# Tidy-up of constants, scratch views and names across the attention and expert halves

A Trainium2 kernel in raw Bass, reviewed for correctness before it was run.

## The reference

~~~python
import math
import jax, jax.numpy as jnp
from jax import lax
import numpy as np
D_MODEL = 1024
BATCH = 1
SEQ = 1024
DEPTH = 1
HEAD_DIM = 64
SWA_Q_HEADS = 8
SWA_KV_HEADS = 2
SWA_GROUP = SWA_Q_HEADS // SWA_KV_HEADS
WINDOW = 128
SWA_BLOCK = 128
DIFF_HEADS = 4
DIFF_QBLOCK = 128
ROPE_THETA = 10000.0
N_EXPERTS = 32
TOP_K = 4
D_FF = D_MODEL
SWIGLU_LIMIT = 7.0
SWIGLU_ALPHA = 1.702
MOE_BLOCK = 128
RMS_EPS = 1e-5
SWA_Q_W = SWA_Q_HEADS * HEAD_DIM
SWA_KV_W = SWA_KV_HEADS * HEAD_DIM
DIFF_QK_W = DIFF_HEADS * 2 * HEAD_DIM
DIFF_V_W = DIFF_HEADS * 2 * HEAD_DIM
IN_SPLITS = (SWA_Q_W, SWA_KV_W, SWA_KV_W, DIFF_QK_W, DIFF_QK_W, DIFF_V_W, D_MODEL, D_MODEL)
IN_WIDTH = sum(IN_SPLITS)
kernel_name = "hybrid_swa_sink_diffattn_gated_moe"
def rms_norm(x, g):
    xf = x.astype(jnp.float32)
    y = xf * lax.rsqrt(jnp.mean(xf * xf, axis=-1, keepdims=True) + RMS_EPS)
    return (y * g.astype(jnp.float32)).astype(x.dtype)
def rope_tables(seq, dim):
    pos = jnp.arange(seq, dtype=jnp.float32)
    inv_freq = ROPE_THETA ** (-jnp.arange(0, dim, 2, dtype=jnp.float32) / dim)
    ang = pos[:, None] * inv_freq[None, :]
    return jnp.cos(ang), jnp.sin(ang)
def apply_rope(x, cos, sin):
    x1, x2 = jnp.split(x.astype(jnp.float32), 2, axis=-1)
    c = cos[None, :, None, :]
    s = sin[None, :, None, :]
    return jnp.concatenate([x1 * c - x2 * s, x2 * c + x1 * s], axis=-1).astype(x.dtype)
def sliding_window_attention(q, k, v, sinks):
    B, S = q.shape[0], q.shape[1]
    nb = S // SWA_BLOCK
    qb = q.reshape(B, nb, SWA_BLOCK, SWA_KV_HEADS, SWA_GROUP, HEAD_DIM)
    kb = k.reshape(B, nb, SWA_BLOCK, SWA_KV_HEADS, HEAD_DIM)
    vb = v.reshape(B, nb, SWA_BLOCK, SWA_KV_HEADS, HEAD_DIM)
    def with_prev(t):
        prev = jnp.pad(t[:, :-1], ((0, 0), (1, 0), (0, 0), (0, 0), (0, 0)))
        return jnp.concatenate([prev, t], axis=2)
    kc, vc = with_prev(kb), with_prev(vb)
    s = jnp.einsum('bnqhgd,bnkhd->bnhgqk', qb, kc).astype(jnp.float32) * (HEAD_DIM ** -0.5)
    qi = jnp.arange(SWA_BLOCK)[:, None] + SWA_BLOCK
    kj = jnp.arange(2 * SWA_BLOCK)[None, :]
    band = (kj <= qi) & (qi - kj < WINDOW)
    has_prev = (jnp.arange(nb)[:, None, None] > 0) | (kj[None] >= SWA_BLOCK)
    mask = band[None] & has_prev
    s = jnp.where(mask[None, :, None, None], s, -jnp.inf)
    sink = sinks.astype(jnp.float32).reshape(SWA_KV_HEADS, SWA_GROUP)
    sink_b = jnp.broadcast_to(sink[None, None, :, :, None, None], s.shape[:-1] + (1,))
    p = jax.nn.softmax(jnp.concatenate([s, sink_b], axis=-1), axis=-1)[..., :-1]
    o = jnp.einsum('bnhgqk,bnkhd->bnqhgd', p.astype(v.dtype), vc)
    return o.reshape(B, S, SWA_Q_W)
def diff_attention(q, k, v, lam):
    B, S = q.shape[0], q.shape[1]
    nb = S // DIFF_QBLOCK
    kpos = jnp.arange(S)
    scale = HEAD_DIM ** -0.5
    def block(i):
        start = i * DIFF_QBLOCK
        qi = lax.dynamic_slice_in_dim(q, start, DIFF_QBLOCK, axis=1)
        s = jnp.einsum('bqhcd,bkhcd->bhcqk', qi, k).astype(jnp.float32) * scale
        qpos = start + jnp.arange(DIFF_QBLOCK)
        causal = kpos[None, :] <= qpos[:, None]
        p = jax.nn.softmax(jnp.where(causal, s, -jnp.inf), axis=-1)
        a = p[:, :, 0] - lam * p[:, :, 1]
        return jnp.einsum('bhqk,bkhe->bqhe', a.astype(v.dtype), v)
    o = lax.map(block, jnp.arange(nb))
    return o.transpose(1, 0, 2, 3, 4).reshape(B, S, DIFF_HEADS, 2 * HEAD_DIM)
def moe_ffn(x, router_w, router_b, w1, b1, w2, b2):
    B, S, D = x.shape
    N = B * S
    xf = x.reshape(N, D)
    logits = (xf @ router_w + router_b).astype(jnp.float32)
    top_vals, top_idx = lax.top_k(logits, TOP_K)
    gates = jax.nn.softmax(top_vals, axis=-1)
    A = N * TOP_K
    flat_e = top_idx.reshape(A).astype(jnp.int32)
    flat_tok = jnp.arange(A, dtype=jnp.int32) // TOP_K
    flat_w = gates.reshape(A)
    order = jnp.argsort(flat_e, stable=True)
    se, stok, sw = flat_e[order], flat_tok[order], flat_w[order]
    counts = jnp.bincount(flat_e, length=N_EXPERTS).astype(jnp.int32)
    padded = (counts + MOE_BLOCK - 1) // MOE_BLOCK * MOE_BLOCK
    grp_start = jnp.cumsum(counts) - counts
    pad_end = jnp.cumsum(padded)
    pad_start = pad_end - padded
    dest = pad_start[se] + jnp.arange(A, dtype=jnp.int32) - grp_start[se]
    n_rows = (-(-A // MOE_BLOCK) + N_EXPERTS) * MOE_BLOCK
    n_blocks = n_rows // MOE_BLOCK
    row_tok = jnp.zeros((n_rows,), jnp.int32).at[dest].set(stok)
    row_w = jnp.zeros((n_rows,), jnp.float32).at[dest].set(sw)
    block_start = jnp.arange(n_blocks, dtype=jnp.int32) * MOE_BLOCK
    block_e = jnp.minimum(jnp.searchsorted(pad_end, block_start, side='right'), N_EXPERTS - 1)
    xb = xf[row_tok].reshape(n_blocks, MOE_BLOCK, D)
    def expert_block(args):
        xblk, e = args
        h = xblk @ w1[e] + b1[e]
        g, u = jnp.split(h, 2, axis=-1)
        g = jnp.minimum(g, SWIGLU_LIMIT)
        u = jnp.clip(u, -SWIGLU_LIMIT, SWIGLU_LIMIT)
        act = g * jax.nn.sigmoid(SWIGLU_ALPHA * g) * (u + 1.0)
        return act @ w2[e] + b2[e]
    yb = lax.map(expert_block, (xb, block_e)).reshape(n_rows, D)
    y = jnp.zeros((N, D), yb.dtype).at[row_tok].add(yb * row_w[:, None].astype(yb.dtype))
    return y.reshape(B, S, D).astype(x.dtype)
def setup_inputs(seed: int = 0) -> dict:
    key = jax.random.key(seed)
    ks = jax.random.split(key, 22)
    n = lambda k, shape, s: jax.random.normal(k, shape, jnp.float32) * s
    L, D, E, F = DEPTH, D_MODEL, N_EXPERTS, D_FF
    return {
        "x": n(ks[0], (BATCH, SEQ, D), 1.0),
        "attn_norm_g": 1.0 + n(ks[1], (L, D), 0.01),
        "w_in": n(ks[2], (L, D, IN_WIDTH), D ** -0.5),
        "b_in": n(ks[3], (L, IN_WIDTH), 0.02),
        "swa_sinks": n(ks[4], (L, SWA_Q_HEADS), 0.5),
        "diff_lambda_q1": n(ks[5], (L, HEAD_DIM), 0.1),
        "diff_lambda_k1": n(ks[6], (L, HEAD_DIM), 0.1),
        "diff_lambda_q2": n(ks[7], (L, HEAD_DIM), 0.1),
        "diff_lambda_k2": n(ks[8], (L, HEAD_DIM), 0.1),
        "diff_subln_g": 1.0 + n(ks[9], (L, 2 * HEAD_DIM), 0.01),
        "w_swa_out": n(ks[10], (L, SWA_Q_W, D), SWA_Q_W ** -0.5),
        "w_diff_out": n(ks[11], (L, DIFF_V_W, D), DIFF_V_W ** -0.5),
        "w_o": n(ks[12], (L, D, D), D ** -0.5),
        "ffn_norm_g": 1.0 + n(ks[13], (L, D), 0.01),
        "router_w": n(ks[14], (L, D, E), D ** -0.5),
        "router_b": n(ks[15], (L, E), 0.01),
        "w1": n(ks[16], (L, E, D, 2 * F), D ** -0.5),
        "b1": n(ks[17], (L, E, 2 * F), 0.01),
        "w2": n(ks[18], (L, E, F, D), F ** -0.5),
        "b2": n(ks[19], (L, E, D), 0.01),
        "final_norm_g": 1.0 + n(ks[20], (D,), 0.01),
    }
def reference(x, attn_norm_g, w_in, b_in, swa_sinks, diff_lambda_q1, diff_lambda_k1,
              diff_lambda_q2, diff_lambda_k2, diff_subln_g, w_swa_out, w_diff_out, w_o,
              ffn_norm_g, router_w, router_b, w1, b1, w2, b2, final_norm_g):
    B, S = x.shape[0], x.shape[1]
    cos, sin = rope_tables(S, HEAD_DIM)
    split_at = [int(i) for i in np.cumsum(IN_SPLITS)[:-1]]
    f32 = jnp.float32
    for l in range(DEPTH):
        h = rms_norm(x, attn_norm_g[l])
        proj = h @ w_in[l] + b_in[l]
        qa, ka, va, qb, kb, vb, ga, gb = jnp.split(proj, split_at, axis=-1)
        qa = apply_rope(qa.reshape(B, S, SWA_Q_HEADS, HEAD_DIM), cos, sin)
        ka = apply_rope(ka.reshape(B, S, SWA_KV_HEADS, HEAD_DIM), cos, sin)
        va = va.reshape(B, S, SWA_KV_HEADS, HEAD_DIM)
        ya = sliding_window_attention(qa, ka, va, swa_sinks[l]) @ w_swa_out[l]
        qb = apply_rope(qb.reshape(B, S, 2 * DIFF_HEADS, HEAD_DIM), cos, sin).reshape(B, S, DIFF_HEADS, 2, HEAD_DIM)
        kb = apply_rope(kb.reshape(B, S, 2 * DIFF_HEADS, HEAD_DIM), cos, sin).reshape(B, S, DIFF_HEADS, 2, HEAD_DIM)
        vb = vb.reshape(B, S, DIFF_HEADS, 2 * HEAD_DIM)
        lam_init = 0.8 - 0.6 * math.exp(-0.3 * l)
        lam = (jnp.exp(jnp.sum(diff_lambda_q1[l].astype(f32) * diff_lambda_k1[l].astype(f32)))
               - jnp.exp(jnp.sum(diff_lambda_q2[l].astype(f32) * diff_lambda_k2[l].astype(f32)))
               + lam_init)
        ob = rms_norm(diff_attention(qb, kb, vb, lam), diff_subln_g[l]) * (1.0 - lam_init)
        yb = ob.reshape(B, S, DIFF_V_W) @ w_diff_out[l]
        mixed = jax.nn.sigmoid(ga) * ya + jax.nn.sigmoid(gb) * yb
        x = x + mixed @ w_o[l]
        x = x + moe_ffn(rms_norm(x, ffn_norm_g[l]), router_w[l], router_b[l], w1[l], b1[l], w2[l], b2[l])
    return rms_norm(x, final_norm_g)
_drawn_inputs = setup_inputs
def setup_inputs(seed=0):
    import zlib
    import numpy as np
    out = dict(_drawn_inputs(seed))
    spreads = {}
    factors = {'swa_sinks': 7.391,
     'diff_lambda_q1': 29.08,
     'diff_subln_g': 7.894,
     'b1': 8.0,
     'b2': 46.537,
     'final_norm_g': 200.0,
     'ffn_norm_g': 2.922,
     'router_b': 8.872}
    for name, (base, spread) in spreads.items():
        noise = np.random.default_rng([zlib.crc32(name.encode()), seed]).standard_normal(out[name].shape)
        drawn = base * np.exp(spread * noise) if base else spread * noise
        out[name] = __import__('jax').numpy.asarray(drawn.astype(out[name].dtype))
    for name, factor in factors.items():
        out[name] = (out[name] * factor).astype(out[name].dtype)
    return out
~~~

## The kernel before

This version passed the check below.

Parts that the change does not touch are left out, as marked.

~~~python
import numpy as np
from contextlib import ExitStack
import concourse.bass as bass
from concourse import mybir
F32 = mybir.dt.float32
BF16 = mybir.dt.bfloat16
I32 = mybir.dt.int32
U32 = mybir.dt.uint32
ALU = mybir.AluOpType
ACT = mybir.ActivationFunctionType
AX = mybir.AxisListType
P = 128
D = 1024
S = 1024
NT = S // P
KD = D // P
HD = 64
SWA_HEADS, SWA_KV = 8, 2
DIFF_HEADS = 4
NEXP, TOPK = 32, 4
FF = 1024
EPS = 1e-5
ATT_SCALE = HD ** -0.5
LAM_INIT = 0.8 - 0.6
NEG = -1.0e30
C_QA, C_KA, C_VA, C_QB, C_KB, C_VB, C_GA, C_GB, C_END = 0, 512, 640, 768, 1280, 1792, 2304, 3328, 4352
NCAT = C_GA
CHUNKS = [(C_QA, 512), (C_KA, 256), (C_QB, 512), (C_KB, 512), (C_VB, 512)]
TURNED_CHUNKS = 4
UNITS = [(kind, i, j) for i in range(NT) for j in range(4) for kind in ("swa", "diff")]
NU = len(UNITS)
def shape_constants():
    q, k = np.arange(P)[:, None], np.arange(P)[None, :]
    ident = np.eye(P, dtype=np.float32)
    causal = np.where(k <= q, 0.0, NEG).astype(np.float32)
    before = np.where(k > q, 0.0, NEG).astype(np.float32)
    pos = np.arange(S, dtype=np.float32)
    inv = np.float32(10000.0) ** (-np.arange(0, HD, 2, dtype=np.float32) / np.float32(HD))
# ... lines 39 to 41 left out
    sin = np.concatenate([-s, s], 1).reshape(NT, P, HD).transpose(1, 0, 2).reshape(P, NT * HD)
    return np.ascontiguousarray(np.concatenate([ident, before, causal], 1)), np.ascontiguousarray(np.concatenate([cos, sin], 1))
def units_before(kind, u):
    return sum(1 for x in UNITS[:u] if x[0] == kind)
def keys_of(unit):
    kind, i, _ = unit
    if kind == "diff":
        return list(range(i + 1))
    return [i - 1, i] if i else [0]
def program(nc, a):
    with ExitStack() as kept:
        tabs_s = kept.enter_context(nc.sbuf_tensor("tabs_s", [P, 3 * P], F32))
        reg_h = kept.enter_context(nc.sbuf_tensor("reg_h", [P, 8192], F32))
        reg_r = kept.enter_context(nc.sbuf_tensor("reg_r", [P, 3 * 8192], F32))
        x_back = kept.enter_context(nc.semaphore("x_back"))
        attention_half(nc, a, tabs_s, reg_h, reg_r, x_back)
        expert_half(nc, a, tabs_s, reg_h, reg_r, x_back)
def attention_half(nc, a, tabs_s, reg_h, reg_r, x_back):
    tabs, rope = shape_constants()
# ... lines 61 to 63 left out
    with ctx:
        def sb(name, shape, dt=F32):
            return ctx.enter_context(nc.sbuf_tensor(name, shape, dt))
        def sem(name):
            return ctx.enter_context(nc.semaphore(name))
        pair = [ctx.enter_context(nc.psum_tensor(f"pair{i}", [P, 1024], F32)) for i in range(2)]
        bank = [pair[i // 2][:, 512 * (i % 2):512 * (i % 2 + 1)] for i in range(4)]
        bank += [ctx.enter_context(nc.psum_tensor(f"bank{i}", [P, 512], F32))[:, :] for i in range(4, 8)]
        ident, causal, band = tabs_s[:, 0:P], tabs_s[:, 2 * P:3 * P], tabs_s[:, P:3 * P]
        small = sb("small", [P, 256])
        eps_c = small[:, 0:1]
        ss1, rms1, rstd1 = small[:, 8:16], small[:, 16:24], small[:, 24:32]
        lam_s, lam_e, neg_lam = small[:, 32:34], small[:, 34:36], small[:, 36:37]
# ... lines 77 to 94 left out
        reg_g = sb("reg_g", [P, 2048])
        hT = reg_h[:, :].rearrange("p (k n) -> p k n", k=KD)
        x2 = reg_h[:, :].rearrange("p (t n) -> p t n", t=NT)
        qaT = reg_qa[:, :].rearrange("p (j n) -> p j n", j=4)
        qbT = reg_qb[:, :].rearrange("p (j n) -> p j n", j=4)
# ... lines 100 to 118 left out
        ring = [reg_ka[:, 0:1024], reg_ka[:, 1024:2048], reg_g[:, 0:1024], reg_g[:, 1024:2048]]
        sg = [[early[:, (2 * b + c) * 512:(2 * b + c + 1) * 512] for c in range(2)] for b in range(2)]
        first_in, rope_in, late_in = sem("first_in"), sem("rope_in"), sem("late_in")
        x_in = [sem("x_in0"), sem("x_in1")]
# ... lines 123 to 141 left out
        N_FIRST, N_ROPE, N_LATE = 2 * 16, 2 * 16, 10 * 16
        NPROJ = len(CHUNKS) * NT
        block = ctx.enter_context(nc.Block())
        @block.sync
        def _(sp):
# ... lines 147 to 150 left out
            def load_chunk(c):
                at, n = CHUNKS[c]
                if c >= 2:
                    sp.wait_ge(proj_done, NT * (c - 1))
                sp.dma_start(wch[c % 2][:, 0:8 * n].rearrange("p (k n) -> p k n", k=KD),
                             w_in_d[:, :, at:at + n]).then_inc(w_in_s[c % 2], 16)
            load_chunk(0)
            for t in range(2, NT):
# ... lines 159 to 167 left out
            sp.dma_start(sinks, a["swa_sinks"][0].partition_broadcast(P)).then_inc(late_in, 16)
            with nc.allow_non_contiguous_dma(reason="2048 gate biases, one for a partition"):
                for n in range(4):
                    sp.dma_start(gate_bias[:, 4 * n:4 * n + 4],
                                 a["b_in"][0, C_GA + 512 * n:C_GA + 512 * (n + 1)].rearrange("(k p) -> p k", p=P)).then_inc(late_in, 16)
            for c in range(2, len(CHUNKS)):
                load_chunk(c)
# ... lines 175 to 198 left out
        def _(act):
            def norm_rms(t):
                act.wait_ge(x_in[t % 2], 16 * (t // 2 + 1))
                act.activation(junk, xin[t % 2], ACT.Square, accum_out=ss1[:, t:t + 1])
                act.drain()
                act.activation(rms1[:, t:t + 1], ss1[:, t:t + 1], ACT.Sqrt, bias=eps_c, scale=1.0 / D).then_inc(rms_ready, 1)
            def store_h(t):
                act.wait_ge(h_turned, 2 * t + 1)
# ... lines 207 to 257 left out
            act.wait_ge(o_taken, NU)
            act.activation(rmsb, ssb, ACT.Sqrt, bias=eps_c, scale=1.0 / (2 * HD)).then_inc(subln_rms, 1)
            for i in range(NT):
                act.wait_ge(o_turned, 2 * i + 1)
# ... lines 262 to 271 left out
        def _(dve):
            dve.memset(eps_c, EPS).then_inc(lam_dot, 1)
            def norm(t):
                dve.wait_ge(rms_ready, t + 1)
# ... lines 276 to 285 left out
            def bias_and_rope(n):
# ... lines 287 to 292 left out
                if c == 4:
                    dve.tensor_tensor(vb[:, t, :], b[:, :], bias_b[:, at:at + w], ALU.add).then_inc(proj_taken, 1)
                    return
                w = P if c == 1 else 512
                if c == 1:
                    dve.tensor_tensor(va[:, t, :], b[:, P:2 * P], bias_b[:, at + P:at + 2 * P], ALU.add)
                x = biased[n % 2]
                dve.tensor_tensor(x[:, 0:w], b[:, 0:w], bias_b[:, at:at + w], ALU.add).then_inc(proj_taken, 1)
                dve.drain()
                heads = w // HD
# ... lines 303 to 432 left out
            for m in range(2 * KD):
# ... lines 434 to 439 left out
                dve.drain()
                dve.tensor_tensor(mixT[:, d, half * 512:(half + 1) * 512], sg[m % 2][0], sg[m % 2][1], ALU.add).then_inc(mix_done, 1)
        @block.tensor
        def _(pe):
# ... lines 444 to 467 left out
            def turn_rope(n):
                c, t = divmod(n, NT)
                if c >= TURNED_CHUNKS:
                    return
                pe.wait_ge(rope_ready, n + 1)
                if n >= 2:
# ... lines 474 to 501 left out
            def turn_p(u):
# ... lines 503 to 510 left out
                tiles = [(c, m) for c in range(2) for m in range(n)] if kind == "swa" else [(0, m) for m in range(n)]
                for at, (c, m) in enumerate(tiles):
                    ins = pe.transpose(bank[4 + at // 4][:, (at % 4) * P:(at % 4 + 1) * P],
                                       probs[u % 2][c][:, m * P:(m + 1) * P], ident)
                    if at == len(tiles) - 1:
                        ins.then_inc(p_turned, 1 if at > 3 else 2)
                    elif at == 3:
                        ins.then_inc(p_turned, 1)
            def product(u):
# ... lines 520 to 528 left out
                if kind == "swa":
                    for c in range(2):
                        for m, kt in enumerate(keys):
                            at = c * len(keys) + m
                            ins = pe.matmul(o[:, c * HD:(c + 1) * HD], pT[u % 2][:, at * P:(at + 1) * P],
                                            va[:, kt, c * HD:(c + 1) * HD], start=(m == 0), stop=(m == len(keys) - 1))
                else:
# ... lines 536 to 578 left out
                for br in range(2):
                    if m >= 2:
                        pe.wait_ge(mix_done, m - 1)
                    oT = (qaT, qbT)[br]
                    for j in range(4):
                        ins = pe.matmul(bank[2 + br + 2 * (m % 2)], w_sd[:, br, j, d * P:(d + 1) * P], oT[:, j, tok],
                                        start=(j == 0), stop=(j == 3))
                    ins.then_inc(y_ready, 1)
            pe.wait_ge(wo_in, 16)
CAP = 384
CT = CAP // P
VARIANTS = [96] + list(range(128, CAP + 1, 16))
EXTRA = NEXP + (S * TOPK) // (CAP + 1)
NLIST = 48
CANDS = 2 * NEXP
ROWS = S + CAP
PIECES = 4
PC = FF // PIECES
SWIGLU_LIMIT, SWIGLU_ALPHA = 7.0, 1.702
def expert_constants():
    p = np.arange(P)
    f = np.zeros((P, 640), np.float32)
    f[:, 0:CAP] = np.arange(CAP)[None, :]
    f[:, 384:387] = S + p[:, None] + P * np.arange(CT)[None, :]
    f[:CANDS, 387] = CAP * (1 + p[:CANDS] // NEXP)
    f[:CANDS, 388] = p[:CANDS] % NEXP
    f[:, 389] = 1.0
# ... lines 606 to 614 left out
    b[:, 304] = 1.0
    return f, b
def expert_half(nc, a, tabs_s, reg_h, reg_r, x_back):
    fc, bc = expert_constants()
# ... lines 619 to 621 left out
    xn_d = nc.dram_tensor("xn_rows", [ROWS, D], F32, kind="Internal").ap()
    acc_d = nc.dram_tensor("acc_rows", [ROWS, D], F32, kind="Internal").ap()
    with ExitStack() as ctx:
        def sb(name, shape, dt=F32):
            return ctx.enter_context(nc.sbuf_tensor(name, shape, dt))
        def sem(name):
            return ctx.enter_context(nc.semaphore(name))
        bank = [ctx.enter_context(nc.psum_tensor(f"xbank{i}", [P, 512], F32)) for i in range(8)]
        x2 = reg_h[:, :].rearrange("p (t n) -> p t n", t=NT)
        w1r = reg_r[:, 0:16384].rearrange("p (q k h c) -> p q k h c", q=PIECES, k=KD, h=2)
        w2r = reg_r[:, 16384:].rearrange("p (q k c) -> p q k c", q=PIECES, k=KD)
        mixT = reg_r[:, 8192:16384].rearrange("p (k n) -> p k n", k=KD)
        wo_s = reg_r[:, 16384:].rearrange("p (k n) -> p k n", k=KD)
        xg = sb("xg", [P, CT, D])
        xT = sb("xT", [P, KD, CAP])
        actT = sb("actT", [P, KD, CAP])
        yT = sb("yT", [P, KD, CAP])
        yrow = sb("yrow", [P, CT, D])
        b1T = sb("b1T", [P, NEXP, 2 * KD])
        rankm = sb("rankm", [P, NEXP, NT])
        gparts = sb("gparts", [P, NEXP, NT, 3], BF16)
        fcs = sb("fcs", [P, 640])
        bcs = sb("bcs", [P, 305], BF16)
        lists = sb("lists", [P, 3, NLIST])
        listi = sb("listi", [P, 3, NLIST], I32)
        nitem = sb("nitem", [P, 1], I32)
        sm = sb("sm", [P, 512])
        onehot = sb("onehot", [P, NT, CAP], BF16)
        at = 0
        gl = [reg_h[:, at + n * CAP:at + (n + 1) * CAP] for n in range(2)]
        ul = [reg_h[:, at + (2 + n) * CAP:at + (3 + n) * CAP] for n in range(2)]
        sg = [reg_h[:, at + (4 + n) * CAP:at + (5 + n) * CAP] for n in range(2)]
        xgf, xTf, actf, yTf, yrf = (v[:, :, :].rearrange("p a b -> p (a b)") for v in (xg, xT, actT, yT, yrow))
        xn = [xgf[:, 0:D], xgf[:, D:2 * D]]
        g2_b = xgf[:, 2 * D:3 * D]
        xnT = [xTf[:, n * D:(n + 1) * D].rearrange("p (k s) -> p k s", k=KD) for n in range(2)]
        junk = xTf[:, 2 * D:3 * D]
        b1n = actf[0:NEXP, 0:2 * FF]
        rw = actf[:, 2 * FF:2 * FF + 256].rearrange("p (k e) -> p k e", k=KD)
        rb_b = actf[:, 2 * FF + 256:2 * FF + 288]
        b2n = yTf[0:NEXP, 0:D]
        gT = yTf[0:NEXP, D:2 * D]
        zero = yTf[:, 2 * D:3 * D]
        lg = yrf[:, 0:256].rearrange("p (t e) -> p t e", t=NT)
        gates = yrf[:, 256:512].rearrange("p (t e) -> p t e", t=NT)
        hot = yrf[:, 512:640].rearrange("p (k e) -> p k e", k=TOPK)
        maskf = yrf[:, 640:896].rearrange("p (t e) -> p t e", t=NT)
        maskb = yrf[:, 896:1152].bitcast(BF16).rearrange("p (t e) -> p t e", t=NT)
# ... lines 670 to 673 left out
        iota_e = fcs[:, 0:NEXP]
        iota_s = fcs[:, 0:CAP]
        unused_row = fcs[:, 384:387]
        cand_first, cand_exp = fcs[0:CANDS, 387:388], fcs[0:CANDS, 388:389]
# ... lines 678 to 681 left out
        one_b = bcs[:, 304:305]
        eps_c = sm[:, 0:1]
        ss2, rms2, rstd2 = sm[:, 8:16], sm[:, 16:24], sm[:, 24:32]
        top = sm[:, 32:96].rearrange("p (t k) -> p t k", t=NT)
        topi = sm[:, 96:160].bitcast(U32).rearrange("p (t k) -> p t k", t=NT)
        topf = sm[:, 160:192].rearrange("p (t k) -> p t k", t=NT)
        ex = sm[:, 192:224].rearrange("p (t k) -> p t k", t=NT)
        ntop, exs, rexs = sm[:, 224:232], sm[:, 232:240], sm[:, 240:248]
        cand_n, cand_flag, cand_pos = sm[0:CANDS, 248:249], sm[0:CANDS, 249:250], sm[0:CANDS, 250:251]
        rk, rk0, basec = sm[:, 256:264], sm[:, 264:272], sm[:, 272:273]
        b1c = sm[:, 280:296]
        idxa, gatea = sm[:, 344:347].bitcast(I32), sm[:, 348:351]
        idxf, padf = sm[:, 320:323], sm[:, 324:327]
        idxg, gateg = sm[:, 328:331].bitcast(I32), sm[:, 332:335]
        idxs, gates_s = sm[:, 336:339].bitcast(I32), sm[:, 340:343]
        ss3, rms3, rstd3 = sm[:, 352:360], sm[:, 360:368], sm[:, 368:376]
        spare = sm[0:1, 384:400]
        route_in, xn_out, acc_out, zero_out = sem("route_in"), [sem("xn_out0"), sem("xn_out1")], sem("acc_out"), sem("zero_out")
        setup, order_in = sem("setup"), sem("order_in")
        rms2_ready, xn_ready, xn_turned, xnT_act, xnT_dve = (sem(n) for n in ("rms2_ready", "xn_ready", "xn_turned", "xnT_act", "xnT_dve"))
        logits_done, logits_taken, top_ready, ex_ready, mask_ready = (sem(n) for n in ("logits_done", "logits_taken", "top_ready", "ex_ready", "mask_ready"))
        count_done, flag_ready, pos_done, cand_ready, list_done, list_ready = (
            sem(n) for n in ("count_done", "flag_ready", "pos_done", "cand_ready", "list_done", "list_ready"))
        gt_done, gt_taken, b2_done, acc_ready = (sem(n) for n in ("gt_done", "gt_taken", "b2_done", "acc_ready"))
        b1_turned, b1_taken = sem("b1_turned"), sem("b1_taken")
        w1_in = [sem(f"w1_in{q}") for q in range(PIECES)]
        w2_in = [sem(f"w2_in{q}") for q in range(PIECES)]
        o_proj, x2_done = sem("o_proj"), sem("x2_done")
        hot_ready, slots_done, slots_ready = sem("hot_ready"), sem("slots_done"), sem("slots_ready")
        rows_in, waits_taken = sem("rows_in"), sem("waits_taken")
        x_turned, xT_act, xT_dve = sem("x_turned"), sem("xT_act"), sem("xT_dve")
# ... lines 713 to 719 left out
        fin_g, fin_junk = yTf[:, 0:D], yrf[:, 0:D]
        def by_slots(eng, count, body):
            def choose(vs):
                if len(vs) == 1:
                    body(vs[0])
                    return
                half = (len(vs) + 1) // 2
                with eng.If(count <= vs[half - 1]):
                    choose(vs[:half])
                with eng.Else():
                    choose(vs[half:])
            choose(VARIANTS)
        def by_tiles(eng, count, body):
            with eng.If(count <= P):
                body(1)
            with eng.Else():
                with eng.If(count <= 2 * P):
                    body(2)
                with eng.Else():
                    body(3)
        def item(eng, what, i):
            return eng.value_load(listi[0:1, what, bass.ds(i, 1)], min_val=0, max_val=(NEXP - 1, CAP)[what])
        def items(eng):
            eng.wait_ge(list_ready, 1)
            return eng.value_load(nitem[0:1, 0:1], min_val=NEXP, max_val=EXTRA)
        w1_d = a["w1"][0].rearrange("e (k p) (h q c) -> e q p k h c", p=P, h=2, q=PIECES)
        w2_d = a["w2"][0].rearrange("e (k p) (q c) -> e q p k c", p=P, q=PIECES)
        fin_d = a["out"][0].rearrange("(t p) n -> t p n", p=P)
        block = ctx.enter_context(nc.Block())
        @block.sync
        def _(sp):
            sp.dma_start(fcs[:, :], fc_d).then_inc(route_in, 16)
            sp.dma_start(g2_b, a["ffn_norm_g"][0].partition_broadcast(P)).then_inc(route_in, 16)
            sp.dma_start(rw, a["router_w"][0].rearrange("(k p) e -> p k e", p=P)).then_inc(route_in, 16)
            sp.dma_start(rb_b, a["router_b"][0].partition_broadcast(P)).then_inc(route_in, 16)
            sp.dma_start(b1n, a["b1"][0]).then_inc(route_in, 16)
            sp.dma_start(b2n, a["b2"][0]).then_inc(route_in, 16)
            sp.wait_ge(setup, 2)
            for m in range(CT):
                sp.dma_start(xn_d[S + m * P:S + (m + 1) * P, :], zero).then_inc(zero_out, 16)
                sp.dma_start(acc_d[S + m * P:S + (m + 1) * P, :], zero).then_inc(zero_out, 16)
            def first_piece(q):
                for half in range(2):
                    sp.dma_start(w1r[:, q, :, half, :], w1_d[0, q, :, :, half, :]).then_inc(w1_in[q], 16)
            for q in range(PIECES // 2):
                first_piece(q)
            for t in range(NT):
                sp.wait_ge(xn_ready, t + 1)
                sp.dma_start(xn_d[t * P:(t + 1) * P, :], xn[t % 2]).then_inc(xn_out[t % 2], 16)
            sp.wait_ge(o_proj, 2 * NT)
            for q in range(PIECES // 2, PIECES):
                first_piece(q)
            for q in range(PIECES):
                sp.dma_start(w2r[:, q, :, :], w2_d[0, q]).then_inc(w2_in[q], 16)
            for t in range(NT):
                sp.wait_ge(acc_ready, 2 * (t + 1))
                sp.dma_start(acc_d[t * P:(t + 1) * P, :], x2[:, t, :]).then_inc(acc_out, 16)
            n_items = items(sp)
            with sp.Fori(0, EXTRA - 1) as i:
                with sp.If(i + 1 < n_items):
                    e = item(sp, 0, i + 1)
                    for q in range(PIECES):
                        sp.wait_ge(up_done, i * KD + (q + 1) * (KD // PIECES))
                        for half in range(2):
                            sp.dma_start(w1r[:, q, :, half, :],
                                         w1_d[bass.ds(e, 1), q, :, :, half, :].rearrange("o p k c -> (o p) k c")).then_inc(w1_in[q], 16)
                    for q in range(PIECES):
                        sp.wait_ge(down_done, i * KD + (q + 1) * (KD // PIECES))
                        sp.dma_start(w2r[:, q, :, :], w2_d[bass.ds(e, 1), q].rearrange("o p k c -> (o p) k c")).then_inc(w2_in[q], 16)
            sp.wait_ge(rows_added, n_items * (16 * CT) + 16)
            sp.dma_start(fin_g, a["final_norm_g"].partition_broadcast(P)).then_inc(f_g, 16)
# ... lines 791 to 797 left out
        def _(pool):
            pool.dma_start(bcs[:, :], bc_d).then_inc(order_in, 16)
            def take_waits(before):
                pool.wait_ge(waits_taken, before)
                pool.tensor_tensor(spare[:, 8:9], fcs[0:1, 0:1], fcs[0:1, 1:2], ALU.add).then_inc(waits_taken, 1)
            pool.memset(spare[:, 8:9], 0.0).then_inc(waits_taken, 1)
            def gather(i_next, n):
                def rows(tiles):
                    pool.wait_ge(slots_ready, i_next + 1)
                    if not (isinstance(i_next, int) and i_next == 0):
                        pool.wait_ge(x_turned, CT * 2 * i_next)
                        take_waits(2 * i_next - 2 if isinstance(i_next, bass.RuntimeValue) else 1)
                    for m in range(tiles):
                        pool.indirect_dma_start(out=xg[:, m, :], out_offset=None, in_=xn_d,
                                                in_offset=bass.IndirectOffsetOnAxis(ap=idxg[:, m:m + 1].bitcast(U32), axis=0)).then_inc(rows_in, 16)
                    for m in range(tiles, CT):
                        pool.dma_start(spare[:, m:m + 1], fcs[0:1, m:m + 1]).then_inc(rows_in, 16)
                by_tiles(pool, n, rows)
            def scatter(i, n):
                def rows(tiles):
                    pool.wait_ge(sslots_ready, i + 1)
                    pool.wait_ge(yrow_act, CT * (i + 1) + 1)
                    pool.wait_ge(yrow_dve, CT * (i + 1) + 1)
                    take_waits(2 * i + 3)
                    for m in range(tiles):
                        pool.indirect_dma_start(out=acc_d, out_offset=bass.IndirectOffsetOnAxis(ap=idxs[:, m:m + 1].bitcast(U32), axis=0),
                                                in_=yrow[:, m, :], in_offset=None, compute_op=ALU.add).then_inc(rows_added, 16)
                    for m in range(tiles, CT):
                        pool.dma_start(spare[:, 4 + m:5 + m], fcs[0:1, m:m + 1]).then_inc(rows_added, 16)
                by_tiles(pool, n, rows)
            n_items = items(pool)
            for n in range(2):
                pool.wait_ge(xn_out[n], 16 * NT // 2)
            pool.wait_ge(zero_out, 32 * CT)
            pool.dma_start(spare[:, 9:10], fcs[0:1, 0:1]).then_inc(rows_added, 16)
            gather(0, item(pool, 1, 0))
            gather(1, item(pool, 1, 1))
            pool.wait_ge(acc_out, 16 * NT)
            with pool.Fori(0, EXTRA) as i:
                with pool.If(i < n_items):
                    n_now, n_next = item(pool, 1, i), item(pool, 1, i + 2)
                    gather(i + 2, n_next)
                    scatter(i, n_now)
        @block.scalar
        def _(act):
            act.wait_ge(setup, 1)
            def norm_rms(t):
                act.wait_ge(x2_done, 2 * (t + 1))
                act.activation(junk, x2[:, t, :], ACT.Square, accum_out=ss2[:, t:t + 1])
                act.drain()
                act.activation(rms2[:, t:t + 1], ss2[:, t:t + 1], ACT.Sqrt, bias=eps_c, scale=1.0 / D).then_inc(rms2_ready, 1)
            def store_xn(t):
                act.wait_ge(xn_turned, 2 * t + 1)
                if t >= 2:
                    act.wait_ge(logits_done, t - 1)
                act.activation(xnT[t % 2][:, 0:4, :], bank[4 + 2 * (t % 2)][:, :].rearrange("p (k n) -> p k n", k=4), ACT.Copy).then_inc(xnT_act, 1)
            for t in range(NT + 4):
                if t >= 4:
                    act.wait_ge(top_ready, t - 3)
                    act.activation(ex[:, t - 4, :], top[:, t - 4, 0:TOPK], ACT.Exp, bias=ntop[:, t - 4:t - 3],
                                   accum_out=exs[:, t - 4:t - 3]).then_inc(ex_ready, 1)
                if t < NT:
# ... lines 860 to 873 left out
            def sigmoids(i, n):
                def body(nv):
                    for f in range(KD):
                        act.wait_ge(gate_ready, i * KD + (f + 1))
                        act.activation(sg[f % 2][:, 0:nv], gl[f % 2][:, 0:nv], ACT.Sigmoid, scale=SWIGLU_ALPHA).then_inc(sig_ready, 1)
                by_slots(act, n, body)
            def store_y(i, n):
                def body(nv):
                    if nv <= P:
                        act.sem_inc(down_taken, KD)
                        return
                    for d in range(KD):
                        act.wait_ge(down_done, i * KD + (d + 1))
                        act.activation(yT[:, d, 0:nv], bank[4 + d % 2][:, 0:nv], ACT.Copy).then_inc(down_taken, 1)
                by_slots(act, n, body)
            def weigh_y(i, n):
                def tiles(nt):
                    act.wait_ge(sslots_ready, i + 1)
                    if nt == 1:
                        act.wait_ge(down_done, i * KD + KD // 2)
                        act.activation(yrow[:, 0, 0:512], bank[4][:, :], ACT.Copy, scale=gates_s[:, 0:1]).then_inc(yrow_act, CT)
                        return
                    for m in range(nt):
                        act.wait_ge(y_turned, i * 2 * CT + (2 * m + 1))
                        act.activation(yrow[:, m, 0:512], bank[(6, 4, 6)[m]][:, :], ACT.Copy, scale=gates_s[:, m:m + 1]).then_inc(yrow_act, 1 + (CT - nt) * (m == nt - 1))
                by_tiles(act, n, tiles)
            n_items = items(act)
            act.sem_inc(yrow_act, 1)
            turn_x(0, item(act, 1, 0))
            with act.Fori(0, EXTRA) as i:
                with act.If(i < n_items):
                    n_now, n_next = item(act, 1, i), item(act, 1, i + 1)
                    sigmoids(i, n_now)
                    turn_x(i + 1, n_next)
                    store_y(i, n_now)
                    weigh_y(i, n_now)
            for t in range(NT):
                act.wait_ge(f_in[t], 16)
                act.activation(fin_junk, fin[t], ACT.Square, accum_out=ss3[:, t:t + 1])
                act.drain()
                act.activation(rms3[:, t:t + 1], ss3[:, t:t + 1], ACT.Sqrt, bias=eps_c, scale=1.0 / D).then_inc(f_rms, 1)
        @block.vector
        def _(dve):
            dve.memset(eps_c, EPS).then_inc(setup, 1)
            dve.memset(zero, 0.0).then_inc(setup, 1)
            def residual(t):
                if t == 0:
                    dve.wait_ge(x_back, 16)
                for half in range(2):
                    v = x2[:, t, half * 512:(half + 1) * 512]
                    dve.wait_ge(o_proj, 2 * t + half + 1)
                    dve.tensor_tensor(v, v, bank[2 + half][:, :], ALU.add).then_inc(x2_done, 1)
            def norm(t):
                if t == 0:
                    dve.wait_ge(route_in, 6 * 16)
                    dve.wait_ge(order_in, 16)
                dve.wait_ge(rms2_ready, t + 1)
                dve.reciprocal(rstd2[:, t:t + 1], rms2[:, t:t + 1])
# ... lines 932 to 942 left out
            def best(t):
# ... lines 944 to 950 left out
                dve.drain()
                dve.tensor_copy(topf[:, t, :], topi[:, t, 0:TOPK]).then_inc(top_ready, 1)
            def gate(t):
                dve.wait_ge(ex_ready, t + 1)
                dve.reciprocal(rexs[:, t:t + 1], exs[:, t:t + 1])
                dve.drain()
                dve.tensor_scalar(ex[:, t, :], ex[:, t, :], rexs[:, t:t + 1], None, ALU.mult)
                for k in range(TOPK):
                    dve.tensor_scalar(hot[:, k, :], iota_e, topf[:, t, k:k + 1], None, ALU.is_equal)
                dve.drain()
                dve.tensor_tensor(maskf[:, t, :], hot[:, 0, :], hot[:, 1, :], ALU.add)
                dve.tensor_scalar(gates[:, t, :], hot[:, 0, :], ex[:, t, 0:1], None, ALU.mult)
                for k in range(1, TOPK):
                    dve.drain()
                    if k >= 2:
# ... lines 966 to 1007 left out
            dve.tensor_copy(lists[:, 0, 0:NEXP], iota_e)
            dve.tensor_scalar(lists[:, 1, 0:NEXP], bank[2][:, 256:256 + NEXP], float(CAP), None, ALU.min)
            dve.tensor_copy(cand_n, bank[2][0:CANDS, 300:301])
            dve.drain()
            dve.tensor_tensor(cand_flag, cand_n, cand_first, ALU.is_gt)
            dve.tensor_scalar(cand_v[0:CANDS, 0, :], ones_f[0:CANDS, :], cand_exp, None, ALU.mult)
            dve.tensor_scalar(cand_v[0:CANDS, 2, :], ones_f[0:CANDS, :], cand_first, None, ALU.mult)
            dve.tensor_scalar(cand_n, cand_n, cand_first, float(CAP), ALU.subtract, ALU.min)
            dve.drain()
            dve.tensor_scalar(cand_v[0:CANDS, 1, :], ones_f[0:CANDS, :], cand_n, None, ALU.mult).then_inc(flag_ready, 1)
            add_b2(range(0, 2))
            dve.wait_ge(pos_done, 1)
            dve.tensor_copy(cand_pos, bank[0][0:CANDS, 0:1])
            dve.tensor_scalar(nitem[:, :], bank[0][:, 1:2], float(NEXP), None, ALU.add)
            dve.drain()
            dve.tensor_scalar(cand_hot[0:CANDS, :], iota_e[0:CANDS, 0:NLIST - NEXP], cand_pos, cand_flag, ALU.is_equal, ALU.mult).then_inc(cand_ready, 1)
# ... lines 1024 to 1062 left out
            def swiglu(i, n):
                def body(nv):
                    for f in range(KD):
                        b = 2 * (f % 2)
                        g, u, s = gl[f % 2][:, 0:nv], ul[f % 2][:, 0:nv], sg[f % 2][:, 0:nv]
                        dve.wait_ge(up_done, i * KD + (f + 1))
                        dve.tensor_scalar(g, bank[b][:, 0:nv], b1c[:, f:f + 1], SWIGLU_LIMIT, ALU.add, ALU.min).then_inc(gate_ready, 1)
# ... lines 1070 to 1078 left out
            def weigh_y(i, n):
                def tiles(nt):
                    if nt == 1:
                        dve.wait_ge(down_done, (i + 1) * KD)
                        dve.tensor_scalar(yrow[:, 0, 512:1024], bank[5][:, :], gates_s[:, 0:1], None, ALU.mult).then_inc(yrow_dve, CT)
                        return
                    for m in range(nt):
                        dve.wait_ge(y_turned, i * 2 * CT + (2 * m + 2))
# ... lines 1087 to 1107 left out
            pass_on()
            slots(1)
            add_b2(range(10, 2 * NT))
            turn_x(0, item(dve, 1, 0))
            dve.wait_ge(zero_out, 32 * CT)
            dve.memset(yT[:, :, :], 0.0)
            dve.memset(actT[:, :, VARIANTS[0]:P], 0.0)
            read_slots(1)
            slots(2)
            dve.wait_ge(b1_taken, 1)
            bias(0)
            dve.wait_ge(acc_out, 16 * NT)
            with dve.Fori(0, EXTRA) as i:
                with dve.If(i < n_items):
                    n_now, n_next = item(dve, 1, i), item(dve, 1, i + 1)
                    swiglu(i, n_now)
                    keep_slots(i)
                    pass_on()
                    read_slots(i + 2)
                    turn_x(i + 1, n_next)
                    bias(i + 1)
                    slots(i + 3)
                    weigh_y(i, n_now)
            dve.wait_ge(f_g, 16)
            for t in range(NT):
# ... lines 1133 to 1138 left out
        def _(pe):
# ... lines 1140 to 1148 left out
            def logits(t):
                if t == 0:
                    pe.wait_ge(route_in, 6 * 16)
                    pe.wait_ge(order_in, 16)
                pe.wait_ge(xnT_act, t + 1)
                pe.wait_ge(xnT_dve, t + 1)
# ... lines 1155 to 1245 left out
            def down(i, n):
                def body(nv):
                    if nv <= P:
                        for q in range(PIECES):
# ... lines 1250 to 1257 left out
                            ins.then_inc(down_done, KD // PIECES)
                        return
                    for d in range(KD):
                        q, c = divmod(d * P, PC)
# ... lines 1262 to 1273 left out
            def turn_y(i, n):
                def tiles(nt):
                    if nt == 1:
                        pe.sem_inc(y_turned, 2 * CT)
                        return
                    pe.wait_ge(down_taken, (i + 1) * KD)
                    pe.wait_ge(xT_act, (i + 2) * CT)
# ... lines 1281 to 1289 left out
                by_tiles(pe, n, tiles)
            n_items = items(pe)
            b2_product(range(4, 6))
            slots(0)
            b2_product(range(6, 2 * NT))
            pe.wait_ge(slots_ready, 1)
            slots(1)
            pe.wait_ge(acc_ready, 2 * NT)
            turn_x(0, item(pe, 1, 0))
            reg_now, reg_next, reg_after = (pe.alloc_register(n) for n in ("tokens_now", "tokens_next", "tokens_after"))
            pe.reg_load(reg_now, listi[0:1, 1, 0:1])
            pe.reg_load(reg_next, listi[0:1, 1, 1:2])
            with pe.Fori(0, EXTRA) as i:
                with pe.If(i < n_items):
                    n_now, n_next = pe.snap(reg_now), pe.snap(reg_next)
                    up(i, n_now)
                    pe.reg_load(reg_after, listi[0:1, 1, bass.ds(i + 2, 1)])
                    pe.wait_ge(yrow_act, i * CT + 1)
                    pe.wait_ge(yrow_dve, i * CT + 1)
                    slots(i + 2)
                    turn_x(i + 1, n_next)
                    down(i, n_now)
                    turn_y(i, n_now)
                    pe.reg_mov(reg_now, reg_next)
                    pe.reg_mov(reg_next, reg_after)
_INS = ["x", "attn_norm_g", "w_in", "b_in", "swa_sinks", "diff_lambda_q1", "diff_lambda_k1", "diff_lambda_q2", "diff_lambda_k2",
        "diff_subln_g", "w_swa_out", "w_diff_out", "w_o", "ffn_norm_g", "router_w", "router_b", "w1", "b1", "w2", "b2", "final_norm_g"]
def kernel(**inputs):
    import concourse.bacc as bacc
    from concourse.bass_utils import run_bass_kernel_spmd
    nc = bacc.Bacc("TRN2", target_bir_lowering=False, num_devices=1)
    arrays, args = {}, {}
    for name in _INS:
        v = np.ascontiguousarray(inputs[name])
        arrays[f"in_{name}"] = v
        args[name] = nc.dram_tensor(f"in_{name}", v.shape, mybir.dt.from_np(v.dtype), kind="ExternalInput").ap()
    args["out"] = nc.dram_tensor("out_rows", (1, S, D), F32, kind="ExternalOutput").ap()
    program(nc, args)
    r = run_bass_kernel_spmd(nc, [arrays], core_ids=[0])
    return r.results[0]["out_rows"]
~~~

## The change

The edit is meant to leave the instruction stream as it was and make the source easier to read. Constants with no user (`SWA_HEADS`, `SWA_KV`, `DIFF_HEADS`, `C_VA`, `C_END`) are dropped. `EXTRA` becomes `MAX_ITEMS`, and the semaphore `setup` becomes `consts_ready`. The three pairs of SwiGLU scratch views are built by one nested comprehension in place of three lines with a fixed base of zero.

~~~diff
--- before.py
+++ after.py
@@ -14,17 +14,15 @@
 S = 1024
 NT = S // P
 KD = D // P
 HD = 64
-SWA_HEADS, SWA_KV = 8, 2
-DIFF_HEADS = 4
 NEXP, TOPK = 32, 4
 FF = 1024
 EPS = 1e-5
 ATT_SCALE = HD ** -0.5
 LAM_INIT = 0.8 - 0.6
 NEG = -1.0e30
-C_QA, C_KA, C_VA, C_QB, C_KB, C_VB, C_GA, C_GB, C_END = 0, 512, 640, 768, 1280, 1792, 2304, 3328, 4352
+C_QA, C_KA, C_QB, C_KB, C_VB, C_GA, C_GB = 0, 512, 768, 1280, 1792, 2304, 3328
 NCAT = C_GA
 CHUNKS = [(C_QA, 512), (C_KA, 256), (C_QB, 512), (C_KB, 512), (C_VB, 512)]
 TURNED_CHUNKS = 4
 UNITS = [(kind, i, j) for i in range(NT) for j in range(4) for kind in ("swa", "diff")]
@@ -587,9 +585,9 @@
             pe.wait_ge(wo_in, 16)
 CAP = 384
 CT = CAP // P
 VARIANTS = [96] + list(range(128, CAP + 1, 16))
-EXTRA = NEXP + (S * TOPK) // (CAP + 1)
+MAX_ITEMS = NEXP + (S * TOPK) // (CAP + 1)
 NLIST = 48
 CANDS = 2 * NEXP
 ROWS = S + CAP
 PIECES = 4
@@ -646,12 +644,9 @@
         listi = sb("listi", [P, 3, NLIST], I32)
         nitem = sb("nitem", [P, 1], I32)
         sm = sb("sm", [P, 512])
         onehot = sb("onehot", [P, NT, CAP], BF16)
-        at = 0
-        gl = [reg_h[:, at + n * CAP:at + (n + 1) * CAP] for n in range(2)]
-        ul = [reg_h[:, at + (2 + n) * CAP:at + (3 + n) * CAP] for n in range(2)]
-        sg = [reg_h[:, at + (4 + n) * CAP:at + (5 + n) * CAP] for n in range(2)]
+        gl, ul, sg = ([reg_h[:, (2 * v + n) * CAP:(2 * v + n + 1) * CAP] for n in range(2)] for v in range(3))
         xgf, xTf, actf, yTf, yrf = (v[:, :, :].rearrange("p a b -> p (a b)") for v in (xg, xT, actT, yT, yrow))
         xn = [xgf[:, 0:D], xgf[:, D:2 * D]]
         g2_b = xgf[:, 2 * D:3 * D]
         xnT = [xTf[:, n * D:(n + 1) * D].rearrange("p (k s) -> p k s", k=KD) for n in range(2)]
@@ -696,9 +691,9 @@
         idxs, gates_s = sm[:, 336:339].bitcast(I32), sm[:, 340:343]
         ss3, rms3, rstd3 = sm[:, 352:360], sm[:, 360:368], sm[:, 368:376]
         spare = sm[0:1, 384:400]
         route_in, xn_out, acc_out, zero_out = sem("route_in"), [sem("xn_out0"), sem("xn_out1")], sem("acc_out"), sem("zero_out")
-        setup, order_in = sem("setup"), sem("order_in")
+        consts_ready, order_in = sem("consts_ready"), sem("order_in")
         rms2_ready, xn_ready, xn_turned, xnT_act, xnT_dve = (sem(n) for n in ("rms2_ready", "xn_ready", "xn_turned", "xnT_act", "xnT_dve"))
         logits_done, logits_taken, top_ready, ex_ready, mask_ready = (sem(n) for n in ("logits_done", "logits_taken", "top_ready", "ex_ready", "mask_ready"))
         count_done, flag_ready, pos_done, cand_ready, list_done, list_ready = (
             sem(n) for n in ("count_done", "flag_ready", "pos_done", "cand_ready", "list_done", "list_ready"))
@@ -740,9 +735,9 @@
         def item(eng, what, i):
             return eng.value_load(listi[0:1, what, bass.ds(i, 1)], min_val=0, max_val=(NEXP - 1, CAP)[what])
         def items(eng):
             eng.wait_ge(list_ready, 1)
-            return eng.value_load(nitem[0:1, 0:1], min_val=NEXP, max_val=EXTRA)
+            return eng.value_load(nitem[0:1, 0:1], min_val=NEXP, max_val=MAX_ITEMS)
         w1_d = a["w1"][0].rearrange("e (k p) (h q c) -> e q p k h c", p=P, h=2, q=PIECES)
         w2_d = a["w2"][0].rearrange("e (k p) (q c) -> e q p k c", p=P, q=PIECES)
         fin_d = a["out"][0].rearrange("(t p) n -> t p n", p=P)
         block = ctx.enter_context(nc.Block())
@@ -753,9 +748,9 @@
             sp.dma_start(rw, a["router_w"][0].rearrange("(k p) e -> p k e", p=P)).then_inc(route_in, 16)
             sp.dma_start(rb_b, a["router_b"][0].partition_broadcast(P)).then_inc(route_in, 16)
             sp.dma_start(b1n, a["b1"][0]).then_inc(route_in, 16)
             sp.dma_start(b2n, a["b2"][0]).then_inc(route_in, 16)
-            sp.wait_ge(setup, 2)
+            sp.wait_ge(consts_ready, 2)
             for m in range(CT):
                 sp.dma_start(xn_d[S + m * P:S + (m + 1) * P, :], zero).then_inc(zero_out, 16)
                 sp.dma_start(acc_d[S + m * P:S + (m + 1) * P, :], zero).then_inc(zero_out, 16)
             def first_piece(q):
@@ -774,9 +769,9 @@
             for t in range(NT):
                 sp.wait_ge(acc_ready, 2 * (t + 1))
                 sp.dma_start(acc_d[t * P:(t + 1) * P, :], x2[:, t, :]).then_inc(acc_out, 16)
             n_items = items(sp)
-            with sp.Fori(0, EXTRA - 1) as i:
+            with sp.Fori(0, MAX_ITEMS - 1) as i:
                 with sp.If(i + 1 < n_items):
                     e = item(sp, 0, i + 1)
                     for q in range(PIECES):
                         sp.wait_ge(up_done, i * KD + (q + 1) * (KD // PIECES))
@@ -832,16 +827,16 @@
             pool.dma_start(spare[:, 9:10], fcs[0:1, 0:1]).then_inc(rows_added, 16)
             gather(0, item(pool, 1, 0))
             gather(1, item(pool, 1, 1))
             pool.wait_ge(acc_out, 16 * NT)
-            with pool.Fori(0, EXTRA) as i:
+            with pool.Fori(0, MAX_ITEMS) as i:
                 with pool.If(i < n_items):
                     n_now, n_next = item(pool, 1, i), item(pool, 1, i + 2)
                     gather(i + 2, n_next)
                     scatter(i, n_now)
         @block.scalar
         def _(act):
-            act.wait_ge(setup, 1)
+            act.wait_ge(consts_ready, 1)
             def norm_rms(t):
                 act.wait_ge(x2_done, 2 * (t + 1))
                 act.activation(junk, x2[:, t, :], ACT.Square, accum_out=ss2[:, t:t + 1])
                 act.drain()
@@ -899,9 +894,9 @@
                 by_tiles(act, n, tiles)
             n_items = items(act)
             act.sem_inc(yrow_act, 1)
             turn_x(0, item(act, 1, 0))
-            with act.Fori(0, EXTRA) as i:
+            with act.Fori(0, MAX_ITEMS) as i:
                 with act.If(i < n_items):
                     n_now, n_next = item(act, 1, i), item(act, 1, i + 1)
                     sigmoids(i, n_now)
                     turn_x(i + 1, n_next)
@@ -913,10 +908,10 @@
                 act.drain()
                 act.activation(rms3[:, t:t + 1], ss3[:, t:t + 1], ACT.Sqrt, bias=eps_c, scale=1.0 / D).then_inc(f_rms, 1)
         @block.vector
         def _(dve):
-            dve.memset(eps_c, EPS).then_inc(setup, 1)
-            dve.memset(zero, 0.0).then_inc(setup, 1)
+            dve.memset(eps_c, EPS).then_inc(consts_ready, 1)
+            dve.memset(zero, 0.0).then_inc(consts_ready, 1)
             def residual(t):
                 if t == 0:
                     dve.wait_ge(x_back, 16)
                 for half in range(2):
@@ -1116,9 +1111,9 @@
             slots(2)
             dve.wait_ge(b1_taken, 1)
             bias(0)
             dve.wait_ge(acc_out, 16 * NT)
-            with dve.Fori(0, EXTRA) as i:
+            with dve.Fori(0, MAX_ITEMS) as i:
                 with dve.If(i < n_items):
                     n_now, n_next = item(dve, 1, i), item(dve, 1, i + 1)
                     swiglu(i, n_now)
                     keep_slots(i)
@@ -1298,9 +1293,9 @@
             turn_x(0, item(pe, 1, 0))
             reg_now, reg_next, reg_after = (pe.alloc_register(n) for n in ("tokens_now", "tokens_next", "tokens_after"))
             pe.reg_load(reg_now, listi[0:1, 1, 0:1])
             pe.reg_load(reg_next, listi[0:1, 1, 1:2])
-            with pe.Fori(0, EXTRA) as i:
+            with pe.Fori(0, MAX_ITEMS) as i:
                 with pe.If(i < n_items):
                     n_now, n_next = pe.snap(reg_now), pe.snap(reg_next)
                     up(i, n_now)
                     pe.reg_load(reg_after, listi[0:1, 1, bass.ds(i + 2, 1)])
~~~

## The check

The check is the build for the chip, then a run in the instruction-level simulator with its race detector on. The run must end, and the outputs must be finite and agree with the reference within bounds. The ways it can end:

A. it passes
B. a data race: two accesses to the same memory (SBUF, PSUM or DRAM) that nothing orders, a PSUM bank conflict among them
C. a semaphore race: a wait that different increments can meet, or an increment or clear that is not ordered with a wait and can change what the wait sees
D. deadlock or hang: instructions wait on each other for ever, whether the build finds the cycle, the simulator stops, or the run times out
E. NaN or inf turns up in an output or on the way
F. wrong values: finite, but they differ from the reference by more than the check allows
G. a read of memory that was never written or still holds another tile's data, or an access out of bounds
H. the build refuses the kernel: no space, an operand or instruction that the hardware rules do not allow, or a check of the builder such as low-precision accumulation
I. the chip stops the program with an error

## The review, before the run

The edit touches Python names and one group of views. It can fail in three ways: an address that moves, a loop bound or semaphore count that changes, or a name that still has a user in lines not shown.

**Column constants.** The new line binds seven names to `0, 512, 768, 1280, 1792, 2304, 3328`. Pairing them with the old nine and leaving out 640 and 4352 gives the same value for each kept name. `CHUNKS` uses only `C_QA, C_KA, C_QB, C_KB, C_VB`. `NCAT = C_GA` is still 2304. The `C_KA` chunk is 256 wide and covers K and V, and the code reaches V through `at + P`, so `C_VA` is not needed there. Safe.

**Scratch views.** The old offsets with `at = 0` were `gl` at n·384, `ul` at (2+n)·384 and `sg` at (4+n)·384. The new expression is `(2 * v + n) * CAP`.
- v=0 gives 0 and 384, v=1 gives 768 and 1152, v=2 gives 1536 and 1920.
- The last view ends at 2304 of 8192 columns.
- The outer generator yields three lists and unpacks into `gl, ul, sg` in that order. Each inner list is built while its own `v` is current, so late binding does no harm.

These bytes alias `x2` rows 0 to 2. The DVE still has `dve.wait_ge(acc_out, 16 * NT)` before its loop, so the stores of `x2` have landed before `gl` is written. ACT reads `gl` only after `gate_ready`. Ordering is unchanged.

**Removed local `at`.** In the visible part of `expert_half`, only the three replaced lines used it. The other uses of `at` belong to `attention_half`, with their own bindings. A later view in a left-out part of `expert_half` could have used it, but no shown line suggests so.

**Renamed semaphore.** The declaration, the two DVE increments, `sp.wait_ge(consts_ready, 2)` and `act.wait_ge(consts_ready, 1)` all changed together.
- The DVE writes `eps_c` first and `zero` second, one increment each, for a total of 2.
- SP stores `zero` only at 2, and ACT starts at 1, which the first memset supplies.
- No count or order moved, and no extra semaphore is allocated.
- No visible semaphore carries the name `consts_ready`.

**Renamed bound.** `MAX_ITEMS = 32 + 4096 // 385 = 42`, the same as `EXTRA`.
- All five engine loops were renamed: SP with `MAX_ITEMS - 1 = 41`, and Pool, ACT, DVE and PE with 42.
- `max_val=MAX_ITEMS` in `items` keeps the same bound.
- The farthest visible list index is `i + 2 = 43`, below `NLIST = 48`.
- The waits that scale with `i` (`up_done`, `down_done`, `yrow_act`, `slots_ready`) see the same trips.

**Memory, PSUM and numerics.** No tensor, bank, DMA shape, dtype or matmul flag changed. PSUM accumulation and bank use, the gathers and scatters, and all arithmetic are those of the version that passed. No read is newly uninitialised and no buffer is reused earlier.

**Least trusted place.** The deleted names deserve the least trust: a left-out line that still used `SWA_HEADS`, `DIFF_HEADS`, `C_VA`, `C_END`, `EXTRA`, `setup` or the local `at` would stop the build with a name error. The visible code writes head counts as literals (`range(4)`, `range(2)`, `w // HD`). `C_GB` was kept although no visible line uses it, which suggests that deletions were checked against actual use. The renames reach every visible use.

Chances: A 95%, B 0.5%, C 0.5%, D 0.5%, E 0.3%, F 0.8%, G 0.4%, H 1.7%, I 0.3%.

Forecast: A

## The result

The version passed the check.

## Why

The version passed, and reading the edit explains why: every rewritten line computes the same value as the line it replaces, or does the same thing under a new name.

**SwiGLU scratch views.** The new line is `gl, ul, sg = ([reg_h[:, (2 * v + n) * CAP:(2 * v + n + 1) * CAP] for n in range(2)] for v in range(3))`. With `CAP = 384` the starts are 0 and 384, then 768 and 1152, then 1536 and 1920. The old lines with `at = 0` give the same six starts, and the last view ends at 2304.

A small slip here would have mattered. Writing `v + 2 * n` would start `gl[1]` and `sg[0]` both at 768. The DVE writes `gl[f % 2]` and ACT writes `sg[f % 2]`, so two engines would share bytes. That variant was not run.

**Reuse of `reg_h`.** The six views lie over the start of `x2`: tiles 0 and 1, and the first 256 columns of tile 2. SP stores `x2` with eight DMAs of `.then_inc(acc_out, 16)`, which add up to 128. The DVE waits with `dve.wait_ge(acc_out, 16 * NT)`, also 128, before its loop. ACT reads `gl` only after `act.wait_ge(gate_ready, i * KD + (f + 1))`, so its `sg` writes follow that wait too. The edit moves none of these.

**The renamed semaphore.** The two DVE memsets increment `consts_ready` once each. SP needs 2 before it stores `zero`; ACT needs 1, and the `eps_c` memset comes first in DVE order. A leftover use of `setup` would have been a Python name error while the program is built. The pass excludes that for every line executed in the build.

**The renamed bound.** `NEXP + (S * TOPK) // (CAP + 1)` is 32 + 4096 // 385 = 42, as before. The loops on ACT, DVE, PE and Pool run 42 trips and SP runs 41, and the body is guarded by `i < n_items`, or `i + 1 < n_items` on SP.

A bound below `n_items` would have left work undone. SP's `sp.wait_ge(rows_added, n_items * (16 * CT) + 16)` would then never be met. Losing SP's `- 1` would have been harmless, because at `i = 41` the guard asks for 42 < `n_items`, and `n_items` is at most 42. Neither variant was run.

**Dropped and kept constants.** The seven kept names pair with `0, 512, 768, 1280, 1792, 2304, 3328`, the old values without 640 and 4352. A value left in by mistake would have failed the unpacking. A swap that moved any of the five names in `CHUNKS` would have loaded the wrong columns of `w_in`. The K and V chunk reaches V through `at + P`, so it needs no `C_VA`.

**What stays open.** The evidence does not include a comparison of the two built instruction streams. That they are identical is a conclusion from the code, with which the pass agrees. No run above shows whether the inputs bring `n_items` near 42.

## On a chip

Nothing shown ran on a chip. By the code, the edit changes no operand address, count or order, so it should add no risk of its own there; whatever a simulator pass leaves open about the version before, including its timing, stays open here.

## The review in hindsight

The forecast was right. The deciding step was to turn each changed expression into numbers: the six view offsets, the bound of 42, the semaphore total of 2 against waits of 2 and 1, and the pairing of the column constants. Once these matched, the main risk left was a name that still had a user in a line not shown. The review named that as the least trusted place and put it under a build refusal.

Two small points are loose. The review says that `C_GB` being kept "suggests that deletions were checked against actual use"; that is weak evidence about the deleted names, and it is the completed build that settles them for the lines it executes. It also calls the overlapped part "`x2` rows 0 to 2", where the third index of `x2` selects columns and the second selects tiles: the views cover tiles 0 and 1 and a quarter of tile 2. Neither affects the conclusion: the completed build answers the first, and for the second the wait on `acc_out` covers all eight stores.

## What to carry to other kernels

In a rename or tidy-up of a kernel, evaluate every rewritten expression to numbers and compare them with the old ones, above all for hand-placed scratch views, where an index in the wrong order can make two engines share bytes. For a renamed semaphore, list its declaration, every increment and every wait, and check that the totals still meet. For a renamed loop bound, check every engine's loop and the waits whose target is computed from the same count. For a deleted name, search the whole source for users: a build shows a leftover use only on the lines it executes, and not where an outer scope binds the same name.
